# A change to a kernel

A Trainium2 kernel in raw Bass. Each change is traced through the code before it is run; then its result is given, and at the end why.

## The inputs

From the reference program:

~~~python
D_MODEL = 1024
BATCH = 1
SEQ = 256
DEPTH = 1
DEC_BATCH = 1
DEC_SEQ = 2048
PAST_LEN = 256
GRID_W = 64
CONV_DIM = 512
CONV_WIDTH = 31
N_HEADS = 8
QK_NOPE = 64
QK_ROPE = 32
V_DIM = 64
Q_LORA = 256
KV_LORA = 128
N_EXPERTS = 16
EXPERT_FF = 512
EC_FACTOR = 2
ROPE_BASE = 10000.0
Q_BLOCK = 128
EPS = 1e-6
IN_SIZES = (2 * CONV_DIM, Q_LORA, KV_LORA, QK_ROPE, 2 * D_MODEL)
IN_COLS = sum(IN_SIZES)
IN_SPLITS = tuple(int(s) for s in np.cumsum(IN_SIZES)[:-1])
kernel_name = 'hybrid_conformer_mla_ec_moe_diffusion_step'
~~~

The reference program's inputs, by name, type and shape:

~~~text
x_prompt: float32 [1, 256, 1024]
x_sample: float32 [1, 2048, 1024]
cache_ckv: float32 [1, 1, 256, 128]
cache_kpe: float32 [1, 1, 256, 32]
c: float32 [1, 1024]
c_ctx: float32 [1024]
w_ada: float32 [1, 1024, 6144]
b_ada: float32 [1, 6144]
norm1: float32 [1, 1024]
w_in: float32 [1, 1024, 3488]
conv_dw: float32 [1, 31, 512]
conv_dw_b: float32 [1, 512]
conv_ln_g: float32 [1, 512]
conv_ln_b: float32 [1, 512]
w_conv_out: float32 [1, 512, 1024]
q_norm: float32 [1, 256]
w_qb: float32 [1, 256, 768]
kv_norm: float32 [1, 128]
w_kvb: float32 [1, 128, 1024]
w_o_mla: float32 [1, 512, 1024]
w_out: float32 [1, 1024, 1024]
norm2: float32 [1, 1024]
w_router: float32 [1, 1024, 16]
w_e_gate: float32 [1, 16, 1024, 512]
w_e_up: float32 [1, 16, 1024, 512]
w_e_down: float32 [1, 16, 512, 1024]
final_norm: float32 [1024]
~~~

## The kernel

This version passes the check below. Parts that the changes do not touch are left out, as marked.

~~~python
from contextlib import ExitStack
import numpy as np
import concourse.bass as bass
from concourse import mybir
F32 = mybir.dt.float32
F32R = mybir.dt.float32r
BF16 = mybir.dt.bfloat16
U32 = mybir.dt.uint32
ACT = mybir.ActivationFunctionType
ALU = mybir.AluOpType
AX = mybir.AxisListType
P = 128
D = 1024
KD = D // P
# ... lines 15 to 19 left out
BLK = 512
# ... lines 21 to 23 left out
CT = CONV // P
TAPS = 31
PAD = TAPS // 2
H = 8
NOPE, ROPE, DV = 64, 32, 64
HQ = NOPE + ROPE
# ... lines 30 to 41 left out
def wait(eng, sem, value):
    if not isinstance(value, int) or value > 0:
        eng.wait_ge(sem, value)
# ... lines 45 to 49 left out
class Scope:
# ... lines 51 to 53 left out
    def sb(self, name, shape, dt=F32):
        return self.ctx.enter_context(self.nc.sbuf_tensor(f"{self.tag}_{name}", shape, dt))
    def ps(self, name, shape):
        return self.ctx.enter_context(self.nc.psum_tensor(f"{self.tag}_{name}", shape, F32))
# ... lines 58 to 75 left out
def front_phase(nc, t, hT_hi, hT_lo, ident, silu, kept):
# ... lines 77 to 85 left out
    OUT = FRONT_OUT + [(j, b) for j in range(2, J) if KINDS[j] in "mg" for b in range(NBL)]
    AT = {jb: n for n, jb in enumerate(OUT)}
# ... lines 88 to 90 left out
    PO = 3
    with ExitStack() as ctx:
# ... lines 93 to 114 left out
        acc = p.ps("acc", [P, BLK])
# ... lines 116 to 129 left out
        o_done, out_done, a_done, b_done = (p.sem(n) for n in ("o_done", "out_done", "a_done", "b_done"))
# ... lines 131 to 136 left out
        with nc.Block() as block:
# ... lines 138 to 198 left out
            def _(act):
# ... lines 200 to 225 left out
                def take(n):
                    j, b = OUT[n]
                    tok, size = BLOCKS[b]
                    act.wait_ge(o_done, n + 1)
# ... lines 230 to 250 left out
                for q in (0, 2):
                    act.activation(mrow[32 * q:32 * q + 2, :], acc[32 * q:32 * q + 2, :], ACT.Copy).then_inc(half_a, 1)
# ... lines 253 to 264 left out
                for j in range(2, J):
# ... lines 266 to 275 left out
                    elif KINDS[j] in "mg":
# ... lines 277 to 286 left out
            def _(pe):
                def ada_rows(u):
                    k, half = u // 2, u % 2
                    pe.wait_ge(wa_ld[u % 3], 16 * (u // 3) + 16)
                    for i in range(2):
                        q = 2 * half + i
                        mm = pe.matmul(acc[32 * q:32 * q + 2, :], silu[:, k], wa(u)[:, i], start=(k == 0), stop=(k == KD - 1))
# ... lines 294 to 304 left out
                def passes(out, j, b):
                    tok, size = BLOCKS[b]
                    s = j % 2
                    for k in range(KD):
                        for w, h, first, final in ((w_hi, hT_hi, k == 0, False), (w_lo, hT_hi, False, False),
                                                   (w_hi, hT_lo, False, k == KD - 1)):
                            mm = pe.matmul(out[:, 0:size], w[:, s, k, :], h[:, k, tok:tok + size], start=first, stop=final)
                    return mm
                def single(j, b):
# ... lines 314 to 316 left out
                    mm.then_inc(o_done, 1)
                    if b == NBL - 1:
                        pe.wait_ge(o_done, n + 1)
# ... lines 320 to 324 left out
                def row_unit(n):
# ... lines 326 to 329 left out
                    for i in range(2):
                        q = 2 * half + i
                        mm = pe.matmul(acc[32 * q:32 * q + 2, :], silu[:, k], wm[:, n % 2, i], start=(k == 0), stop=(k == KD - 1))
# ... lines 333 to 353 left out
                for j in range(2, J):
# ... lines 355 to 374 left out
                    elif KINDS[j] in "mg":
# ... lines 376 to 380 left out
            def _(dve):
# ... lines 382 to 384 left out
                def normalise(q):
# ... lines 386 to 388 left out
                    dve.reciprocal(rstd[:, q % 2], root[:, q % 2]).then_inc(rstd_done, 1)
# ... lines 390 to 406 left out
                def columns():
                    dve.wait_ge(ada_mm, AU)
                    dve.wait_ge(zero_done, 1)
                    for q in (1, 3):
                        dve.tensor_copy(mrow[32 * q:32 * q + 2, :], acc[32 * q:32 * q + 2, :]).then_inc(half_d, 1)
# ... lines 412 to 442 left out
                def add_rows(g):
                    dve.wait_ge(row_mm, 16 * g + 16)
                    dve.wait_ge(brow_ld, 64 * g + 64)
                    for q in range(4):
                        part = slice(32 * q, 32 * q + 2)
                        dve.tensor_tensor(mrow[part, :], acc[part, :], mrow[part, :], ALU.add).then_inc(row_done, 1)
# ... lines 449 to 466 left out
                for j in range(2, J):
# ... lines 468 to 475 left out
                    elif KINDS[j] in "mg":
# ... lines 477 to 484 left out
def latents_phase(nc, t, V, ident, raw, room, other, wc_hi, wc_lo):
    NBL = len(BLOCKS)
    RING, PO, SA, SD = 2, 5, 4, 2
    TILES = [n // P for _, n in BLOCKS]
    OUT = []
# ... lines 490 to 493 left out
    AT = {o: n for n, o in enumerate(OUT)}
    TAKES, ROPES, STAGED, ROTATED = [], [], [], []
# ... lines 496 to 501 left out
    with ExitStack() as ctx:
# ... lines 503 to 506 left out
        wq_hi, wq_lo = (wc_hi[:, 2 * i:2 * i + 2] for i in range(2))
        wk_hi, wk_lo, wv_hi, wv_lo = (wc_lo[:, 2 + i // 2, i % 2 * 512:(i % 2 + 1) * 512] for i in range(4))
        ckv_hi, ckv_lo = other[:, 0:KEYS], other[:, KEYS:2 * KEYS]
        cos, sin = p.sb("cos", [P, S]), p.sb("sin", [P, S])
        wq, wk, wv = p.sb("wq", [P, 2, 8 * P]), p.sb("wk", [P, H * NOPE]), p.sb("wv", [P, H * DV])
# ... lines 512 to 531 left out
        o_done, taken, turned_done, rope_done, kpe_part = (
            p.sem(n) for n in ("o_done", "taken", "turned_done", "rope_done", "kpe_part"))
        with nc.Block() as block:
            @block.sync
            def _(sp):
                def load(b):
                    tok, n = BLOCKS[b]
                    if b >= RING:
                        sp.wait_ge(qlo_done, b - RING + 1)
                        sp.wait_ge(clo_done, b - RING + 1)
                    sp.dma_start(lat[:, b % RING, :, 0:n], t["misc"][0:3 * P, tok:tok + n].rearrange("(k p) n -> p k n", p=P)
                                 ).then_inc(lat_ld[b % RING], 16)
# ... lines 544 to 558 left out
                load(0)
# ... lines 560 to 564 left out
                load(1)
                sp.dma_start(cos[:], t["cos"]).then_inc(trig_ld, 16)
                sp.dma_start(sin[:], t["sin"]).then_inc(trig_ld, 16)
                for b in range(NB):
                    rows = slice(b * ROPE, (b + 1) * ROPE)
# ... lines 570 to 576 left out
                for b in range(NBL):
                    if b + RING < NBL:
                        load(b + RING)
# ... lines 580 to 596 left out
            def _(act):
# ... lines 598 to 614 left out
                def take(o):
                    b, kind, i = o
                    n = AT[o]
                    act.wait_ge(o_done, n + 1)
                    if kind == "v":
                        act.activation(V[:, :, 4 * b + i, :], po[:, n % PO].rearrange("p (h d) -> p h d", h=H), ACT.Copy
# ... lines 621 to 652 left out
            def _(pe):
                def sums(b):
                    pe.wait_ge(sq_done, b + 1)
                    wait(pe, root_done, 2 * b)
                    for i in range(TILES[b]):
                        cols = slice(i * P, (i + 1) * P)
# ... lines 659 to 671 left out
                def project(o):
# ... lines 673 to 675 left out
                    if n >= PO:
                        before = OUT[n - PO]
                        if before[1] in "rp":
                            pe.wait_ge(turned_done, ROPES.index(before) + 1)
                        else:
                            pe.wait_ge(taken, TAKES.index(before) + 1)
                    if kind == "v":
                        keys = slice((4 * b + i) * P, (4 * b + i + 1) * P)
# ... lines 684 to 686 left out
                    elif kind == "k":
                        keys, m = slice(b * BLK, (b + 1) * BLK), slice(i * P, (i + 1) * P)
# ... lines 689 to 691 left out
                    else:
                        at = {"n": 4 * (i // 2) + i % 2, "r": 4 * i + 2, "p": 4 * i + 3}[kind]
                        m = slice(at * P, (at + 1) * P)
# ... lines 695 to 699 left out
                    mm.then_inc(o_done, 1)
# ... lines 701 to 724 left out
            def _(pool):
# ... lines 726 to 733 left out
                def low(b):
                    tok, n = BLOCKS[b]
                    cols = slice(PAST + tok, PAST + tok + n)
# ... lines 737 to 749 left out
            def _(dve):
                def scales(b):
                    dve.wait_ge(root_done, 2 * b + 2)
                    dve.reciprocal(rstd[:, b, :, 0:TILES[b]], root[:, b, :, 0:TILES[b]]).then_inc(rstd_done, 1)
# ... lines 754 to 771 left out
                def rotate(b, i):
                    o = (b, "r", i)
                    tok, n = BLOCKS[b]
                    s, first, at = ROTATED.index(o), ROPES.index(o), AT[o]
                    dve.wait_ge(o_done, at + 1)
# ... lines 777 to 782 left out
                    cols = slice(tok, tok + n)
                    wait(dve, rope_done, s)
                    dve.tensor_tensor(turned[:, 0], po[:, at % PO], cos[:, cols], ALU.mult).then_inc(turned_done, 1)
                    dve.wait_ge(o_done, at + 2)
                    dve.tensor_tensor(turned[:, 1], po[:, (at + 1) % PO], sin[:, cols], ALU.mult).then_inc(turned_done, 1)
                    dve.wait_ge(turned_done, first + 2)
# ... lines 789 to 796 left out
                    dve.tensor_tensor(wq_lo[:, k], wq[:, k], wq_hi[:, k].bitcast(F32), ALU.subtract).then_inc(wq_done, 1)
                dve.wait_ge(trig_ld, 32)
                for b in range(NBL):
                    if b + 1 < NBL:
                        scales(b + 1)
                        norms(b + 1)
                        low(b + 1)
                    for i in range(2):
                        rotate(b, i)
def attention_phase(nc, t, V, ident, raw, c_ld, room, other, wc_hi, wc_lo, wo_hi, wo_lo):
    NS = 9
    STEPS = [(h, b, c) for h in range(H) for b in range(NB + 1) for c in range(NS if b < NB else 1)]
    G = len(STEPS)
# ... lines 810 to 816 stand in the diff
    FIRST = (0, 4, 1, 2, 3, 5, 6, 7)
    def block_of(g):
        h, b, _ = STEPS[g]
        return BH * h + b
    def is_last(g):
        return g + 1 == G or block_of(g + 1) != block_of(g)
    def first_of(j):
        return PER * (j // BH) + NS * (j % BH)
    def last_of(j):
        return first_of(j) + (NS - 1 if j % BH < NB else 0)
    def joins(g):
        return STEPS[g][2] > 0 or is_last(g)
    ADDS = [0]
    for g in range(G):
# ... lines 831 to 834 left out
    for g in range(G):
        UNITS.append(UNITS[-1] + halves_of(g))
    def turns(m):
        return [j for j in range(1, H * BH) if last_of(j) in (m - 2, m - 1)]
    RING = []
    for m in range(G + 2):
        RING += [("unit", UNITS[m] + half) for half in range(halves_of(m))] if m < G else []
        RING += [("turn", 0)] if m == FIRST_MAX - 1 else []
        RING += [("turn", j) for j in turns(m)] if m % 2 == 0 else []
    BANK, BEFORE, LAST_IN = {}, {}, {}
    for at, entry in enumerate(RING):
        BANK[entry] = at % (MXB + SCB) if at < 3 * (MXB + SCB) else at % MXB
# ... lines 847 to 852 stand in the diff
        p = Scope(nc, ctx, "at")
        q_hi = [room[0:HQ + 1, 0:T], other[0:HQ + 1, 0:T]]
# ... lines 855 to 869 stand in the diff
        k_ld, q_ld, kpe_ld, o_st = p.sem("k_ld"), p.sem("q_ld"), p.sem("kpe_ld"), p.sems("o_st", 2)
        hi_piece, lo_piece, lo_first, kpe_hi, kpe_lo = (p.sem(n) for n in ("hi_piece", "lo_piece", "lo_first", "kpe_hi", "kpe_lo"))
        s_mm, exp_done, pv_mm, sum_mm = (p.sem(n) for n in ("s_mm", "exp_done", "pv_mm", "sum_mm"))
        add_d, add_p = p.sem("add_d"), p.sem("add_p")
        m_mm, red_done = p.sem("m_mm"), p.sem("red_done")
        mfin_done, tr_done, row_done = (p.sem(n) for n in ("mfin_done", "tr_done", "row_done"))
        o_done, const_done = p.sem("o_done"), p.sem("const_done")
# ... lines 877 to 887 stand in the diff
                return raw_k[rows, c], k_hi[u][rows, c], k_lo[u][rows, c]
            c = slice((r - 4) * QC, (r - 3) * QC)
            return raw_q[:, c], q_hi[u][0:HQ, c], q_lo[u][:, c]
        def pieces(b, c):
            if b:
                return PIECES
            return max(2, FIRST.index(((key_tiles(b, c) + 2) * P - 1) // KC) + 1)
        def key_tiles(b, c):
            return 2 * c if b < NB else (PAST + S) // P
        def bank_of(entry):
            at = BANK[entry]
            return mx[:, at] if at < MXB else sc[:, at - MXB]
        def max_bank(m, half):
            return bank_of(("unit", UNITS[m] + half)).rearrange("p (q n) -> p q n", n=256)
        with nc.Block() as block:
            @block.sync
            def _(sp):
                def load_first():
                    for r in FIRST:
                        if r < 4:
                            c = slice(r * KC, (r + 1) * KC)
                            sp.dma_start(raw_k[0:NOPE, c], t["k"][0:NOPE, c]).then_inc(first_ld[r], 16)
                        else:
                            c = slice((r - 4) * QC, (r - 3) * QC)
                            sp.dma_start(raw_q[0:NOPE, c], t["qn"][0:NOPE, c]).then_inc(first_ld[r], 16)
                            sp.dma_start(raw_q[NOPE:HQ, c], t["qr"][0:ROPE, c]).then_inc(first_ld[r], 16)
                def load(h):
                    if h > 1:
                        sp.wait_ge(lo_piece, PIECES * (h - 2) + 4)
                    sp.dma_start(raw_k[0:NOPE, :], t["k"][h * NOPE:(h + 1) * NOPE, :]).then_inc(k_ld, 16)
                    if h > 1:
                        sp.wait_ge(lo_piece, PIECES * (h - 1))
                    sp.dma_start(raw_q[0:NOPE, :], t["qn"][h * NOPE:(h + 1) * NOPE, :]).then_inc(q_ld, 16)
                    sp.dma_start(raw_q[NOPE:HQ, :], t["qr"][h * ROPE:(h + 1) * ROPE, :]).then_inc(q_ld, 16)
                def store(j):
                    h, b = j // BH, j % BH
                    tok, n = BLOCKS[b]
                    sp.wait_ge(o_done, j + 1)
                    for half in range(2):
# ... lines 927 to 929 left out
                        if h < H - 1:
                            sp.dma_start(t["sums"][h:h + 1, at:at + n // 2], o[rows:rows + 1, j % 2, 256:256 + n // 2]
                                         ).then_inc(o_st[j % 2], 16)
                def stored(s, j):
                    blocks = [i for i in range(j + 1) if i % 2 == s]
                    return sum(64 if i < BH * (H - 1) else 32 for i in blocks)
                def load_sums(h):
                    for s in range(2):
                        sp.wait_ge(o_st[s], stored(s, BH * h + BH - 1))
                    sp.dma_start(sums[:], t["sums"][h].rearrange("(p n) -> p n", p=P)).then_inc(sums_ld, 16)
                def store_inverse(h):
                    sp.wait_ge(inv_done, h + 1)
                    sp.dma_start(t["inverse"][h].rearrange("(p n) -> p n", p=P), inverse[:]).then_inc(inv_st, 16)
                def load_conv():
                    sp.wait_ge(lo_piece, PIECES * (H - 1))
                    sp.wait_ge(kpe_lo, 1)
                    for s in range(2):
                        sp.dma_start(raw[:, s * 2 * D:(s + 1) * 2 * D].rearrange("p (k n) -> p k n", k=CT),
                                     t["conv"][:, s * BLK:(s + 1) * BLK].rearrange("(k p) n -> p k n", p=P)).then_inc(c_ld[s], 16)
                sp.dma_start(raw_k[NOPE:HQ, :], t["kpe"]).then_inc(kpe_ld, 16)
                load_first()
                for h in range(H):
                    if h + 1 < H:
                        if h == 0:
                            sp.wait_ge(lo_first, PIECES)
                            sp.wait_ge(kpe_lo, 1)
                        load(h + 1)
                    if h == H - 1:
                        load_conv()
                    for b in range(BH):
                        store(BH * h + b)
                        if h and b == 1:
                            store_inverse(h - 1)
                    if h < H - 1:
                        load_sums(h)
                for s in range(2):
                    sp.wait_ge(o_st[s], stored(s, BH * H - 1))
                sp.wait_ge(inv_st, 16 * (H - 1))
            @block.scalar
            def _(act):
                def split(h, r, rows=slice(0, NOPE)):
                    if h == 0:
                        act.wait_ge(first_ld[r], 16 if r < 4 else 32)
                    elif r < 4:
                        act.wait_ge(k_ld, 16 * h)
                    else:
                        act.wait_ge(q_ld, 32 * h)
                    src, hi, _ = piece(h % 2, r, rows)
                    act.activation(hi, src, ACT.Copy).then_inc(hi_piece, 1)
                def take_out(j):
                    if j >= BH * (H - 1):
                        return
                    act.wait_ge(sum_mm, j + 1)
                    wait(act, o_st[j % 2], 64 * (j // 2))
                    act.activation(o[:, j % 2], acc[:, j % 2], ACT.Copy).then_inc(o_done, 1)
                act.wait_ge(kpe_ld, 16)
                for r in FIRST:
                    split(0, r, slice(0, HQ))
                act.activation(k_hi[1][NOPE:HQ, :], raw_k[NOPE:HQ, :], ACT.Copy).then_inc(kpe_hi, 1)
                for g, (h, b, c) in enumerate(STEPS):
                    n = BLOCKS[b][1]
                    for k in range(2):
                        act.wait_ge(s_mm, 2 * g + k + 1)
                        if g >= NW:
                            act.wait_ge(pv_mm, g - NW + 1)
# ... lines 995 to 1016 stand in the diff
            def _(pool):
                for i, r in enumerate(FIRST):
                    pool.wait_ge(hi_piece, i + 1)
                    src, hi, lo = piece(0, r, slice(0, HQ))
                    pool.tensor_tensor(lo, src, hi.bitcast(F32), ALU.subtract).then_inc(lo_first, 1)
                pool.wait_ge(lo_first, PIECES)
                pool.wait_ge(kpe_hi, 1)
                pool.tensor_tensor(k_lo[1][NOPE:HQ, :], raw_k[NOPE:HQ, :], k_hi[1][NOPE:HQ, :].bitcast(F32), ALU.subtract
                                   ).then_inc(kpe_lo, 1)
                pool.wait_ge(kpe_lo, 1)
                for g, (h, b, c) in enumerate(STEPS):
                    if (h, g % PER) in SPLITS:
                        i = SPLITS.index((h, g % PER))
                        pool.wait_ge(w_hi_done, i + 1)
                        hi, lo = weight(i)
                        pool.tensor_tensor(lo, wraw[:], hi.bitcast(F32), ALU.subtract).then_inc(w_lo_done, 1)
                    if not joins(g):
                        continue
                    j, n = block_of(g), BLOCKS[b][1]
# ... lines 1036 to 1040 left out
                    if is_last(g) and c == 0:
                        pool.tensor_copy(part[:, j % 2, 1, 0:n], w[:, g % NW, 1, 0:n]).then_inc(add_p, 1)
                    else:
                        before = w[:, (g - 1) % NW, 1, 0:n] if c == 1 else part[:, j % 2, 1, 0:n]
                        pool.tensor_tensor(part[:, j % 2, 1, 0:n], before, w[:, g % NW, 1, 0:n], ALU.add).then_inc(add_p, 1)
            @block.tensor
            def _(pe):
                def scores(g):
                    h, b, c = STEPS[g]
                    u, (tok, n) = h % 2, BLOCKS[b]
                    if c == 0:
                        pe.wait_ge(row_done, block_of(g) + 1)
                        if b == 0 and h:
                            pe.wait_ge(lo_piece, PIECES * h)
                            if h == 1:
                                pe.wait_ge(kpe_lo, 1)
                    if h == 0 and b < 2:
                        pe.wait_ge(lo_first, pieces(b, c))
                    for k in range(2):
                        tile = 2 * g + k
                        if tile < SCB:
                            pe.wait_ge(red_done, LAST_UNIT[tile] + 1)
                        else:
                            pe.wait_ge(exp_done, tile - SCB + 1)
                        keys = slice((key_tiles(b, c) + k) * P, (key_tiles(b, c) + k + 1) * P)
                        bank = sc[:, tile % SCB, 0:n]
                        pe.matmul(bank, k_hi[u][:, keys], q_hi[u][:, tok:tok + n], start=True, stop=False)
                        pe.matmul(bank, k_lo[u][:, keys], q_hi[u][0:HQ, tok:tok + n], start=False, stop=False)
                        mm = pe.matmul(bank, k_hi[u][0:HQ, keys], q_lo[u][:, tok:tok + n], start=False, stop=True)
                        mm.then_inc(s_mm, 1)
# ... lines 1071 to 1074 left out
                def turn_max(j):
                    bank_free(("turn", j))
                    pe.wait_ge(mfin_done, j + 1)
                    for q in range(BLOCKS[j % BH][1] // P):
                        mm = pe.transpose(bank_of(("turn", j))[0:1, q * P:(q + 1) * P], mfin[:, j % 2, q:q + 1], ident[:])
                    mm.then_inc(tr_done, 1)
                def max_products(m):
                    h, b, c = STEPS[m]
                    u, tok = h % 2, BLOCKS[b][0]
                    k0 = key_tiles(b, c) * P
                    pe.wait_ge(hi_piece, PIECES * h + (PIECES if h else pieces(b, c)))
                    if h == 1 and b == 0 and c == 0:
                        pe.wait_ge(kpe_hi, 1)
                    for half in range(halves_of(m)):
                        bank_free(("unit", UNITS[m] + half))
                        for i in range(2):
                            at = tok + (2 * half + i) * P
                            mm = pe.matmul(max_bank(m, half)[:, i, :], q_hi[u][0:HQ, at:at + P], k_hi[u][0:HQ, k0:k0 + 256],
                                           start=True, stop=True)
                        mm.then_inc(m_mm, 1)
                def values(g):
                    h, b, c = STEPS[g]
                    j, n = block_of(g), BLOCKS[b][1] // 2
                    pe.wait_ge(exp_done, 2 * g + 2)
                    if c == 0:
                        wait(pe, o_done, j - 1)
                    for k in range(2):
                        for half in range(2):
                            mm = pe.matmul(acc[half * DV:(half + 1) * DV, j % 2, 0:n], V[:, h, key_tiles(b, c) + k, :],
                                           w[:, g % NW, k, half * n:(half + 1) * n],
                                           start=(c == 0 and k == 0), stop=(is_last(g) and k == 1), skip_group_check=True)
                    mm.then_inc(pv_mm, 1)
                    if is_last(g):
                        pe.wait_ge(add_d, ADDS[g + 1])
                        pe.wait_ge(add_p, ADDS[g + 1])
                        for k in range(2):
                            for half in range(2):
                                mm = pe.matmul(acc[half * DV:(half + 1) * DV, j % 2, 256:256 + n], ones[:],
                                               part[:, j % 2, k, half * n:(half + 1) * n],
                                               start=(k == 0), stop=(k == 1), skip_group_check=True)
                        mm.then_inc(sum_mm, 1)
                pe.wait_ge(const_done, 3)
# ... lines 1117 to 1137 stand in the diff
            def _(dve):
                def split(h, r, rows=slice(0, NOPE)):
                    dve.wait_ge(hi_piece, PIECES * h + r + 1)
                    src, hi, lo = piece(h % 2, r, rows)
                    dve.tensor_tensor(lo, src, hi.bitcast(F32), ALU.subtract).then_inc(lo_piece, 1)
# ... lines 1143 to 1155 stand in the diff
                    dve.wait_ge(tr_done, j + 1)
                    dve.tensor_scalar(q_hi[j // BH % 2][HQ:HQ + 1, tok:tok + n], bank_of(("turn", j))[0:1, 0:n], -1.0, None, ALU.mult
                                      ).then_inc(row_done, 1)
                def add(g):
                    h, b, c = STEPS[g]
                    j, n = block_of(g), BLOCKS[b][1]
                    if not joins(g):
                        return
                    dve.wait_ge(exp_done, 2 * g + 1)
                    if c < 2:
                        wait(dve, sum_mm, j - 1)
                    else:
                        dve.wait_ge(add_d, ADDS[g])
                    if is_last(g) and c == 0:
                        dve.tensor_copy(part[:, j % 2, 0, 0:n], w[:, g % NW, 0, 0:n]).then_inc(add_d, 1)
                    else:
                        before = w[:, (g - 1) % NW, 0, 0:n] if c == 1 else part[:, j % 2, 0, 0:n]
                        dve.tensor_tensor(part[:, j % 2, 0, 0:n], before, w[:, g % NW, 0, 0:n], ALU.add).then_inc(add_d, 1)
                def invert(h):
                    dve.wait_ge(sums_ld, 16 * h + 16)
                    wait(dve, inv_st, 16 * h)
                    dve.reciprocal(inverse[:], sums[:]).then_inc(inv_done, 1)
                def divide(j):
# ... lines 1179 to 1189 stand in the diff
                for m in range(FIRST_MAX):
# ... lines 1191 to 1211 stand in the diff
                            invert(h - 1)
                        if i % PER in AT and h + 1 < H:
# ... lines 1214 to 1220 stand in the diff
    M = D // P
    NBL = len(BLOCKS)
    RING, GRING, MRING = 6, 4, 3
    with ExitStack() as ctx:
        p = Scope(nc, ctx, "mx")
        c, mixed = raw[:, 0:4 * D].rearrange("p (s k n) -> p s k n", s=2, k=CT), p.sb("mixed", [P, MRING, BLK])
        csum, sq = p.sb("csum", [P, 2, BLK]), p.sb("sq", [P, CT, BLK])
        o, inv = p.sb("o", [P, CT, BLK]), p.sb("inv", [P, CT, BLK])
        c_hi, c_lo = p.sb("c_hi", [P, CT, BLK], F32R), p.sb("c_lo", [P, CT, BLK], F32R)
        o_hi, o_lo = p.sb("o_hi", [P, CT, BLK], F32R), p.sb("o_lo", [P, CT, BLK], F32R)
        gates, pm = p.sb("gates", [P, GRING, BLK]), p.sb("pm", [P, M, BLK])
        root, rstd = raw[:, 4 * D:4 * D + BLK], p.sb("rstd", [P, BLK])
        w1_raw = p.sb("w1_raw", [P, D])
# ... lines 1234 to 1250 left out
        def wait_o(eng, by_pool, first, b, k):
            if b == 0 and k >= 2:
                eng.wait_ge(first, k - 1)
# ... lines 1254 to 1261 left out
        with nc.Block() as block:
            @block.sync
            def _(sp):
# ... lines 1265 to 1269 left out
                def load_o(b):
# ... lines 1271 to 1276 left out
                    for h in range(H - 1):
# ... lines 1278 to 1320 left out
            def _(pool):
# ... lines 1322 to 1324 left out
                def low(b, x, hi, lo, high, done, used):
                    n = BLOCKS[b][1]
                    wait(pool, mm_done, used)
                    for k in range(2 if b == 0 and lo is o_lo else CT):
                        pool.wait_ge(high, CT * b + k + 1)
                        pool.tensor_tensor(lo[:, k, 0:n], x[:, k, 0:n], hi[:, k, 0:n].bitcast(F32), ALU.subtract).then_inc(done, 1)
                def scale(b):
                    n = BLOCKS[b][1]
                    pool.wait_ge(o_ld, 16 * b + 16)
                    pool.wait_ge(inv_ld, 16 * (H - 1) * (b + 1))
# ... lines 1335 to 1409 left out
            def _(dve):
# ... lines 1411 to 1425 left out
                def first_o():
                    dve.wait_ge(o_ld, 16)
                    dve.wait_ge(inv_ld, 16 * (H - 1))
# ... lines 1429 to 1439 left out
                def deviation(b):
# ... lines 1441 to 1443 left out
                    dve.reciprocal(rstd[:, 0:n], root[:, 0:n]).then_inc(rstd_done, 1)
# ... lines 1445 to 1455 left out
                for i in range(2 * M * NBL):
# ... lines 1457 to 1461 left out
                    if b + 1 < NBL:
                        if r == 5 + late:
                            center(b + 1)
                        elif r == 13 + late // 2:
# ... lines 1466 to 1469 left out
            def _(pe):
# ... lines 1471 to 1493 left out
                for i in range(2 * M * NBL):
# ... lines 1495 to 1499 left out
                    if b + 1 < NBL:
                        if r == 4 + late:
                            means(b + 1)
                        elif r == 11 + late // 2:
                            variances(b + 1)
                    wait(pe, gated, i - RING + 1)
                    cols = slice(m * P, (m + 1) * P)
                    w, x = ((wo_hi, wo_lo), (o_hi, o_lo)) if r < M else ((wc_hi, wc_lo), (c_hi, c_lo))
                    for k in range(CT):
                        if r == 0:
                            wait_o(pe, o_lo_done, first_low, b, k)
                        elif r == M:
# ... lines 1512 to 1516 left out
def out_phase(nc, t, tab, pos, ident, raw, m_ld, w1_hi, w1_lo):
# ... lines 1518 to 1521 left out
    with ExitStack() as ctx:
        p = Scope(nc, ctx, "op")
        affT = p.sb("affT", [E, T])
        wraw = p.sb("wraw", [P, 2, D])
# ... lines 1526 to 1545 left out
        raw_at = [wraw[:, 0], wraw[:, 1], y[:, 0], y[:, 1], hT[:, 0].rearrange("p k n -> p (k n)"),
                  hT[:, 1].rearrange("p k n -> p (k n)")]
        w_ld, wr_ld = p.sems("w_ld", KD - W1), p.sem("wr_ld")
# ... lines 1549 to 1568 left out
        same, before, ones = k.sb("same", [P, P]), k.sb("before", [P, P]), k.sb("ones", [P, P])
        same_b = wraw[:, 0, 0:P // 2].bitcast(BF16)
# ... lines 1571 to 1604 left out
        with nc.Block() as block:
            @block.sync
            def _(sp):
# ... lines 1608 to 1613 left out
                for k in range(KD - W1):
                    if k == 2:
                        load_m(1, 1)
                    sp.dma_start(raw_at[k], t["w_out"][(W1 + k) * P:(W1 + k + 1) * P, :]).then_inc(w_ld[k], 16)
# ... lines 1618 to 1628 left out
                for dst, src in ((bits, "rank_bits"), (same, "rank_same"), (before, "rank_before"), (group0, "rank_group0"),
# ... lines 1630 to 1664 left out
            def _(act):
# ... lines 1666 to 1670 left out
                for k in range(KD - W1):
                    act.wait_ge(w_ld[k], 16)
# ... lines 1673 to 1752 left out
            def _(dve):
# ... lines 1754 to 1773 left out
                def normed(j, u, s):
# ... lines 1775 to 1777 left out
                    dve.reciprocal(rstd[:, u:u + 1], root[:, u:u + 1]).then_inc(rstd_done, 1)
# ... lines 1779 to 1781 left out
                def largest(i):
                    dve.wait_ge(lg_done, i + 1)
                    dve.tensor_reduce(top[:], lg, AX.X, ALU.max, negate=True).then_inc(top_done, 1)
                def affinities(i):
                    dve.wait_ge(ex_done, 2 * i + 2)
                    wait(dve, aff_done, 2 * i)
                    dve.reciprocal(einv[:], esum[:]).then_inc(einv_done, 1)
# ... lines 1789 to 1793 left out
                def rank_round(r, src, dst, best, where):
                    cols = slice(8 * r, 8 * r + 8)
# ... lines 1796 to 1915 left out
                for n, compare in ((n_gt, ALU.is_gt), (n_ge, ALU.is_ge)):
                    tail_step(over[:], aff4[:], low[:, 0:1].bitcast(F32), None, compare, op=dve.tensor_scalar)
                    tail_step(n[:], over[:], AX.X, ALU.add, op=dve.tensor_reduce)
# ... lines 1919 to 1939 left out
                tail_step(groups[:], reached, AX.X, ALU.add, op=dve.tensor_reduce)
                tail_step(begun[:], begins, AX.X, ALU.max, op=dve.tensor_reduce)
# ... lines 1942 to 1945 left out
            def _(pe):
# ... lines 1947 to 2038 left out
                pe.matmul(eq_before, before[:], n_eq[:], start=True, stop=False, skip_group_check=True)
                pe.matmul(eq_before, same[:], cum_eq[:], start=False, stop=True, skip_group_check=True).then_inc(sums_done, 1)
                pe.wait_ge(tail, 15)
                pe.matmul(off_sum, before[:], take[:], start=True, stop=False, skip_group_check=True)
# ... lines 2043 to 2046 left out
def moe_phase(nc, t, tab, pos, ident):
# ... lines 2048 to 2054 left out
    with ExitStack() as ctx:
# ... lines 2056 to 2068 left out
        py, y3 = p.ps("py", [P, 2, D]), p.ps("y3", [P, QD])
# ... lines 2070 to 2105 left out
        with nc.Block() as block:
            @block.sync
            def _(sp):
# ... lines 2109 to 2113 left out
                def load(e, u, first, last):
                    for m in range(M):
                        q = M * e + m
                        if first and m == 2:
                            load_gates()
                        if not (first and m < 2):
                            sp.wait_ge(glo_done, q - 1)
                        sp.dma_start(raw_gu[:, m % 2], t["w_gate_up"][bass.ds(q, 1)].rearrange("o p g k n -> (o p) g k n")
                                     ).then_inc(gu_ld[m % 2], 16)
                        if not first:
                            sp.wait_ge(d_mm, q - 3)
                        sp.dma_start(raw_d[:, m], t["w_down"][bass.ds(q * P, P), :]).then_inc(d_ld[m], 16)
                pairs(sp, load)
# ... lines 2127 to 2138 left out
            def _(pool):
# ... lines 2140 to 2182 left out
                def expert(e, u, first, last):
                    for m in range(M):
# ... lines 2185 to 2189 left out
                        if m == 1 and not first:
# ... lines 2191 to 2193 left out
                        if isinstance(e, int) and M * e + m < 6:
                            for ahead in range(2):
                                look_up(4 + 2 * (M * e + m) + ahead)
# ... lines 2197 to 2213 left out
            def _(act):
# ... lines 2215 to 2235 left out
                def expert(e, u, first, last):
                    for m in range(M):
# ... lines 2238 to 2241 left out
                        if not (first and m < 2):
# ... lines 2243 to 2270 left out
            def _(dve):
# ... lines 2272 to 2284 left out
                def x_lo_part(e, i, half, u):
                    at0, n = SL[i]
                    dve.wait_ge(xhi_done, 6 * e + 2 * i + half + 1)
                    part = (slice(None), u, slice(4 * half, 4 * half + 4), slice(at0, at0 + n))
# ... lines 2289 to 2300 left out
                def normed(n):
# ... lines 2302 to 2306 left out
                    dve.reciprocal(rstd[:, u:u + 1], root[:, u:u + 1]).then_inc(rstd_done, 1)
# ... lines 2308 to 2315 left out
                def expert(e, u, first, last):
                    for m in range(M):
# ... lines 2318 to 2331 left out
                        if not (first and m < 2):
# ... lines 2333 to 2339 left out
                        if m == 0 and not first:
# ... lines 2341 to 2361 left out
                dve.reciprocal(rstd_l[:], root_l[:]).then_inc(zrstd_done, 1)
# ... lines 2363 to 2371 left out
            def _(pe):
# ... lines 2373 to 2396 left out
                def expert(e, u, first, last):
                    for m in range(M):
                        q, slot = M * e + m, m % 2
                        pe.wait_ge(glo_done, q + 1)
                        for g in range(2):
                            if m == 0:
                                pe.wait_ge(xlo_done, 6 * e + 6)
                            elif m > 1 and not last:
# ... lines 2405 to 2417 left out
                        if not (first and m == 0):
                            pe.wait_ge(hlo_done, q)
                            pe.wait_ge(dlo_done, q)
                            if m == 1 and not first:
# ... lines 2422 to 2427 left out
                        if not (first and m == 0):
# ... lines 2429 to 2438 left out
def program(nc, t, upto=99):
    with ExitStack() as ctx:
# ... lines 2441 to 2449 left out
        with ExitStack() as hold:
# ... lines 2451 to 2454 left out
            with ExitStack() as split:
                room = split.enter_context(nc.sbuf_tensor("room", [P, 2 * T + 2 * KEYS], F32R))
                wc_hi = split.enter_context(nc.sbuf_tensor("wc_hi", [P, CT, D], F32R))
                wc_lo = split.enter_context(nc.sbuf_tensor("wc_lo", [P, CT, D], F32R))
                wo_hi, wo_lo = (room[:, i * CT * D:(i + 1) * CT * D].rearrange("p (k d) -> p k d", d=D) for i in range(2))
                with ExitStack() as values:
                    V = values.enter_context(nc.sbuf_tensor("V", [P, H, KEYS // P, DV], F32))
                    latents_phase(nc, t, V, ident, raw, room, other, wc_hi, wc_lo)
                    if upto <= 3: return
                    attention_phase(nc, t, V, ident, raw, c_ld, room, other, wc_hi, wc_lo, wo_hi, wo_lo)
                if upto <= 4: return
                mix_phase(nc, t, raw, c_ld, m_ld, wc_hi, wc_lo, wo_hi, wo_lo, w1_hi, w1_lo)
# ... lines 2467 to 2469 left out
SCRATCH = {
    "mod": [2, ADA], "gates": [2 * D, T], "misc": [4 * P, T], "conv": [CONV, T],
    "qn": [H * NOPE, T], "qr": [H * ROPE, T], "k": [H * NOPE, KEYS], "kpe": [ROPE, KEYS], "o": [H * DV, T],
    "sums": [H, T], "inverse": [H, T], "ranked": [S * E, 2], "mixed": [D, T], "x2": [T, D], "h2": [T, D],
}
def rotary_constants():
    half = ROPE // 2
# ... lines 2477 to 2481 left out
    first = d % half < half // 2
    partner = np.where(first, d + half // 2, d - half // 2)
    sign = np.where(first, -1.0, 1.0).astype(np.float32)[:, None]
# ... lines 2485 to 2496 left out
def laid_out(i):
# ... lines 2498 to 2509 left out
    w_qb = i["w_qb"][0].reshape(2, P, H, HQ).transpose(1, 0, 2, 3)
# ... lines 2511 to 2515 left out
    w_kvb = i["w_kvb"][0].reshape(P, H, NOPE + DV)
    w_gate_up = np.stack([i["w_e_gate"][0], i["w_e_up"][0]]).reshape(2, E, KD, P, FF // P, P)
    w_gate_up = w_gate_up.transpose(1, 4, 3, 0, 2, 5).reshape(E * FF // P, P, 2, KD, P)
    a = {
# ... lines 2520 to 2522 left out
        "w_q": np.concatenate(w_q, -1), "w_k": w_kvb[:, :, 0:NOPE].reshape(P, H * NOPE),
        "conv_norm": np.stack([i["conv_ln_g"][0], i["conv_ln_b"][0]]).reshape(2, CT, P).transpose(2, 0, 1),
        "w_conv_out": i["w_conv_out"][0].reshape(CT, P, D).transpose(1, 0, 2),
        "w_o": i["w_o_mla"][0].reshape(CT, P, D).transpose(1, 0, 2),
# ... lines 2527 to 2529 left out
        "w_v": w_kvb[:, :, NOPE:].reshape(P, H * DV),
# ... lines 2531 to 2564 left out
~~~

## The check

Each version is built for the chip and then run in the instruction-level simulator with its race detector on. The run must end, and the outputs must be finite and agree with the reference within bounds. A version can fail by a data race, a semaphore race, a deadlock, NaN or inf, wrong values, a read of memory that it has not written, or a refusal by the build. The simulator fills memory that was never written with NaN and refuses most reads of bytes that still belong to an earlier tile.

## Change 1, to the kernel above

~~~diff
--- before.py
+++ after.py
@@ -810,7 +810,7 @@
     PER = G // H
     BH = NB + 1
     LA, FIRST_MAX, SCB, MXB = 12, NS + 1, 3, 3
-    NW = 4
+    NW, QUAD = 6, 4
     PIECES = 8
     KC, QC = KEYS // 4, T // 4
     AT = {4 + 5 * r // 2: r for r in range(PIECES)}
@@ -847,6 +847,15 @@
         BEFORE[entry] = LAST_IN.get(BANK[entry])
         LAST_IN[BANK[entry]] = entry
     LAST_UNIT = [max(n for (kind, n), at in BANK.items() if kind == "unit" and at == MXB + k) for k in range(SCB)]
+    def ahead(g):
+        if g == 0:
+            return range(FIRST_MAX, LA)
+        return range(LA if g == 1 else g + LA, min(g + LA + 1, G))
+    def grouped(g):
+        return range(max(g - 2, 0), g + QUAD - 2) if g >= 0 else ()
+    def taken_early(g):
+        j = block_of(g)
+        return j + 2 < H * BH and (first_of(j + 2) + 2) // QUAD == (g + 2) // QUAD
     def adds_over(g):
         return ADDS[g + 1] if joins(g) else ADDS[g + 2]
     with ExitStack() as ctx:
@@ -855,15 +864,14 @@
         q_lo = [room[0:HQ, T:2 * T], p.sb("q_lo1", [HQ, T], F32R)]
         k_hi = [room[0:HQ + 1, 2 * T:2 * T + KEYS], other[0:HQ + 1, T:T + KEYS]]
         k_lo = [room[0:HQ, 2 * T + KEYS:2 * T + 2 * KEYS], p.sb("k_lo1", [HQ, KEYS], F32R)]
-        wraw = p.sb("wraw", [P, D])
+        wraw = p.sb("wraw", [P, BLK])
         sums, inverse = p.sb("sums", [P, T // P]), p.sb("inverse", [P, T // P])
-        divisor = p.sb("divisor", [P, 256])
         raw_k, raw_q = raw[0:HQ, 0:KEYS], raw[0:HQ, KEYS:KEYS + T]
         w = p.sb("w", [P, NW, 2, BLK])
         part = p.sb("part", [P, 2, 2, BLK])
         ones = p.sb("ones", [P, DV])
         o = p.sb("o", [P, 2, BLK])
-        mpart, mfin = p.sb("mpart", [P, 2, 4, NS]), p.sb("mfin", [P, 2, 4])
+        mpart, mfin = p.sb("mpart", [P, 4, NS]), p.sb("mfin", [P, 2, 4])
         sc = p.ps("sc", [P, SCB, BLK])
         mx = p.ps("mx", [P, MXB, BLK])
         acc = p.ps("acc", [P, 2, BLK])
@@ -877,11 +885,12 @@
         first_ld = p.sems("first_ld", PIECES)
         sums_ld, inv_done, inv_st, div_done = (p.sem(n) for n in ("sums_ld", "inv_done", "inv_st", "div_done"))
         w_ld, w_hi_done, w_lo_done = p.sem("w_ld"), p.sem("w_hi_done"), p.sem("w_lo_done")
-        SPLITS = [(h, 30) for h in range(1, 5)] + [(H - 1, 6 + 6 * k) for k in range(CT)]
-        LOADS = [(h, l - 4) for h, l in SPLITS]
+        SPLITS = [(h, l) for h in range(1, 5) for l in (24, 30)] + [(H - 1, 4 + 3 * k) for k in range(2 * CT)]
+        LOADS = [(h, l - 2) for h, l in SPLITS]
         def weight(i):
-            hi, lo = (wc_hi, wc_lo) if i < CT else (wo_hi, wo_lo)
-            return hi[:, i % CT], lo[:, i % CT]
+            hi, lo = (wc_hi, wc_lo) if i < 2 * CT else (wo_hi, wo_lo)
+            c = slice(i % 2 * BLK, (i % 2 + 1) * BLK)
+            return hi[:, i // 2 % CT, c], lo[:, i // 2 % CT, c]
         def piece(u, r, rows):
             if r < 4:
                 c = slice(r * KC, (r + 1) * KC)
@@ -995,22 +1004,21 @@
                             act.wait_ge((add_d, add_p)[k], adds_over(g - NW))
                         act.activation(w[:, g % NW, k, 0:n], sc[:, (2 * g + k) % SCB, 0:n], ACT.Exp, scale=SM_SCALE
                                        ).then_inc(exp_done, 1)
-                    if g % 2:
-                        for before in (g - 3, g - 2):
-                            if before >= 0 and is_last(before):
-                                take_out(block_of(before))
+                    for before in grouped(g - 3 if g % QUAD == 3 else g - QUAD if g % QUAD == 0 else -1):
+                        if is_last(before) and taken_early(before) == (g % QUAD == 3):
+                            take_out(block_of(before))
                     l = g % PER
                     if l in AT and h + 1 < H:
                         split(h + 1, AT[l])
                     if (h, l) in LOADS:
                         i = LOADS.index((h, l))
                         wait(act, w_lo_done, i)
-                        act.dma_start(wraw[:], t["w_conv_out" if i < CT else "w_o"][:, i % CT]).then_inc(w_ld, 16)
+                        act.dma_start(wraw[:], t["w_conv_out" if i < 2 * CT else "w_o"][:, i // 2 % CT, i % 2 * BLK:(i % 2 + 1) * BLK]).then_inc(w_ld, 16)
                     if (h, l) in SPLITS:
                         i = SPLITS.index((h, l))
                         act.wait_ge(w_ld, 16 * i + 16)
                         act.activation(weight(i)[0], wraw[:], ACT.Copy).then_inc(w_hi_done, 1)
-                for g in (G - 2, G - 1):
+                for g in range(G - QUAD - 2, G):
                     if is_last(g):
                         take_out(block_of(g))
             @block.gpsimd
@@ -1117,21 +1125,16 @@
                 for m in range(FIRST_MAX):
                     max_products(m)
                 turn_max(0)
-                for g in range(0, G, 2):
-                    scores(g)
-                    for m in (g + LA,) if g else range(FIRST_MAX, LA):
-                        if m < G:
+                for g in range(0, G, QUAD):
+                    for i in range(g, g + QUAD):
+                        scores(i)
+                        for m in ahead(i):
                             max_products(m)
-                    if g:
-                        for j in turns(g + LA):
-                            turn_max(j)
-                    scores(g + 1)
-                    for m in (g + 1 + LA,) if g else range(LA, LA + 2):
-                        if m < G:
-                            max_products(m)
-                    if g:
-                        values(g - 2)
-                        values(g - 1)
+                        if i and i % 2 == 0:
+                            for j in turns(i + LA):
+                                turn_max(j)
+                    for i in range(max(g - 2, 0), g + QUAD - 2):
+                        values(i)
                 values(G - 2)
                 values(G - 1)
             @block.vector
@@ -1143,13 +1146,15 @@
                 def reduce_max(m):
                     h, b, c = STEPS[m]
                     halves, s = halves_of(m), block_of(m) % 2
+                    if c == 0:
+                        wait(dve, mfin_done, block_of(m))
                     for half in range(halves):
                         dve.wait_ge(m_mm, UNITS[m] + half + 1)
-                        dve.tensor_reduce(mpart[:, s, 2 * half:2 * half + 2, c], max_bank(m, half), AX.X, ALU.max
+                        dve.tensor_reduce(mpart[:, 2 * half:2 * half + 2, c], max_bank(m, half), AX.X, ALU.max
                                           ).then_inc(red_done, 1)
                     if is_last(m):
                         dve.wait_ge(red_done, UNITS[m + 1])
-                        dve.tensor_reduce(mfin[:, s, 0:2 * halves], mpart[:, s, 0:2 * halves, 0:c + 1], AX.X, ALU.max
+                        dve.tensor_reduce(mfin[:, s, 0:2 * halves], mpart[:, 0:2 * halves, 0:c + 1], AX.X, ALU.max
                                           ).then_inc(mfin_done, 1)
                 def write_row(j):
                     tok, n = BLOCKS[j % BH]
@@ -1179,11 +1184,11 @@
                     dve.wait_ge(sum_mm, j + 1)
                     first = BH * (H - 1)
                     dve.wait_ge(o_done, j)
-                    dve.reciprocal(divisor[:], acc[:, j % 2, 256:512]).then_inc(div_done, 1)
-                    dve.wait_ge(div_done, j - first + 1)
                     before = [i for i in range(j) if i % 2 == j % 2]
                     wait(dve, o_st[j % 2], sum(64 if i < first else 32 for i in before))
-                    dve.tensor_tensor(o[:, j % 2, 0:256], acc[:, j % 2, 0:256], divisor[:], ALU.mult).then_inc(o_done, 1)
+                    dve.reciprocal(o[:, j % 2, 256:512], acc[:, j % 2, 256:512]).then_inc(div_done, 1)
+                    dve.wait_ge(div_done, j - first + 1)
+                    dve.tensor_tensor(o[:, j % 2, 0:256], acc[:, j % 2, 0:256], o[:, j % 2, 256:512], ALU.mult).then_inc(o_done, 1)
                 dve.memset(ones[:], 1.0).then_inc(const_done, 1)
                 for u in range(2):
                     dve.memset(k_hi[u][HQ:HQ + 1, :].bitcast(F32), 1.0).then_inc(const_done, 1)
@@ -1191,21 +1196,20 @@
                     reduce_max(m)
                 write_row(0)
                 for g in range(0, G, 2):
-                    for m in (g + LA,) if g else range(FIRST_MAX, LA):
-                        if m < G:
-                            reduce_max(m)
+                    for m in ahead(g):
+                        reduce_max(m)
                     if g:
                         for j in turns(g + LA):
                             write_row(j)
                     for i in (g - 2, g - 1):
                         if i >= 0:
                             add(i)
-                    for m in (g + 1 + LA,) if g else range(LA, LA + 2):
-                        if m < G:
-                            reduce_max(m)
-                    for i in (g - 2, g - 1):
-                        if i >= PER * (H - 1) and is_last(i):
-                            divide(block_of(i))
+                    for m in ahead(g + 1):
+                        reduce_max(m)
+                    if g % QUAD == 0:
+                        for i in range(g - QUAD - 2, g - 2):
+                            if i >= PER * (H - 1) and is_last(i):
+                                divide(block_of(i))
                     for i in (g, g + 1):
                         h = STEPS[i][0]
                         if i % PER == 12 and h:
@@ -1214,7 +1218,7 @@
                             split(h + 1, AT[i % PER])
                 add(G - 2)
                 add(G - 1)
-                for i in (G - 2, G - 1):
+                for i in range(G - QUAD - 2, G):
                     if is_last(i):
                         divide(block_of(i))
 def mix_phase(nc, t, raw, c_ld, m_ld, wc_hi, wc_lo, wo_hi, wo_lo, w1_hi, w1_lo):
~~~

### Trace

1. Hunks in order.
- `NW` 4→6, new `QUAD = 4`: slots of `w`.
- New `ahead`, `grouped`, `taken_early`: index helpers.
- `wraw` [P, D]→[P, BLK]; `divisor` removed; `mpart` loses its slot dimension.
- `SPLITS`/`LOADS`/`weight`: 16 half-row pieces, loaded 2 steps ahead instead of 4.
- ACT loop: `take_out` is called at `g % 4` of 3 or 0; DMA slices halved; tail range widened.
- PE loop: four `scores`, then four `values`.
- DVE: `reduce_max` waits on `mfin_done`; `divide` uses `o[:, j % 2, 256:512]`; `divide` calls move to every fourth step.

2. Sizes. Blocks below `NB` have `NS = 9` steps of two key tiles, and `key_tiles` gives tile (PAST+S)//P to the last block, so 18 tiles = 2304 = 256 + 2048. S = 2048 in blocks of 512 gives NB = 4, BH = 5, PER = 4·9+1 = 37, G = 296 = 74·4. Every quad is full: the last PE group is 292, running `values(290..293)`, then 294 and 295 follow. No step is skipped.

3. `ahead`. ahead(0) = 10, 11; ahead(1) = 12, 13; ahead(2) = 14; ahead(295) is empty. This is the removed expressions' order on both PE and DVE. Turns follow the even unit, as in `RING`, so the `BANK` assignment still matches issue order.

4. `mpart`. Does block j overwrite values that block j−1 still needs? At c == 0, `wait(dve, mfin_done, block_of(m))` requires j finished final reductions. For j = 1 it waits for 1. The final reduction itself waits for `red_done` at `UNITS[m + 1]`. Closed.

5. `w` with six slots. exp(g) waits `pv_mm >= g-5`, so values(g−6) is done, and the adds named by `adds_over(g - 6)`. PE group 112 needs exps up to 114 (tile 2·115+1 waits `exp_done` 229, the first half of 114). exp(114) needs values(108), and group 108 ran values(106..109). That chain moves.

6. `divide`. The `o_st` wait now precedes the reciprocal, which writes the upper half of `o`, so the old sums in that half have been stored. `div_done` orders the product after the reciprocal, and `o_done >= j` orders it after the earlier writers. On the Vector engine a read after a write needs such a semaphore, by the Trainium skill's VectorE page. `divisor` has no remaining reader in the printed lines.

7. Weight pieces. For i = 8, `i // 2 % CT` = 0 and column half 0 of `w_o`; for i = 15, row 3, half 1. All 16 pieces are covered once. Load i waits `w_lo_done >= i`; pool waits `w_hi_done` before that, so both readers of `wraw` are finished. `wo_hi` lies in `room`, used by head 6; its first write follows exp(270) or later, whose `s_mm` comes after every head 6 matmul. Closed.

8. Early take-outs. For h = 0, block 3 ends at 35 and block 5 starts at 37; 37//4 = 9 and 39//4 = 9, so it is early. It is taken at step 39, as 39 % 4 = 3 and grouped(36) = 34..37. exp(39) needs scores(39), issued before values(34..37), and values(33), done in group 32. `values(37)` waits `o_done >= 4`, which step 39 supplies. That wait is satisfied.

9. Late take-outs. A block not taken early is taken at the step g % 4 = 0 after its group. Does any ACT instruction before that step depend on it? Consider the one-step last block of head h−1, j = 5h−1, ending at 37h−1. Its group is 4·((37h+1)//4), and its take-out is at that plus 4, which is 37h+5 − (h+1) % 4.
- h = 1: step 40; h = 2: step 76; h = 3: step 116; h = 4: step 152.

The ACT body at l = 4 contains `split(h + 1, AT[l])`, since AT[4] = 0. That is step 41, 78, 115, 152 for the same heads. For h = 4 the take-out precedes the split in the body. For h = 3 the split comes one step earlier than the take-out.

10. What split(4, 0) at step 115 needs. r = 0 gives `act.wait_ge(k_ld, 16 * h)` with h = 4, so 64. `k_ld` is raised by 16 in each `load(h)`, h = 1, 2, 3, 4, so 64 needs `load(4)`. On SP, `load(h + 1)` opens iteration h = 3, after iteration 2 has finished `store(10)` … `store(14)` and `load_sums(2)`. `store(14)` begins with `sp.wait_ge(o_done, 15)`. `o_done` for j < 35 is raised only by ACT's `take_out(j)`; DVE's `divide` starts at j = 35.

11. Is take_out(14) truly not earlier? last_of(14) = 74 + 36 = 110. At step 115, grouped(112) = 110..113 contains 110, but only blocks with `taken_early` true are taken. first_of(16) = 111 + 9 = 120; 122//4 = 30, and 112//4 = 28: false. At step 112, grouped(108) = 106..109 does not contain 110. Steps 113 and 114 get grouped(-1), empty. So the first call is at step 116, behind the split on the same in-order queue.

12. The cycle: ACT waits at step 115 for `k_ld` 64; SP waits in `store(14)` for `o_done` 15; take_out(14) stands after ACT's wait. The ScalarE queue is strict FIFO by the Trainium skill's PSUM page, so ACT cannot pass the split. In the old code block 14 was taken at odd step 113, ahead of 115, which fits the passing version. No timing choice avoids the cycle.

13. Weighing. The other changed accesses traced close on printed waits. The circular wait at head 3 is certain on every schedule; no printed line suggests a race or build refusal before it. The forecast is that the run stops with ACT at step 115.

Verdict before the run: it deadlocks (chance of passing: 3 in 100).

### Result

The version deadlocked.

~~~text
DeadlockException: Deadlock detected!
simulate(): machine quiescent with 16 timeline(s) still parked — deadlock:
  Core 0: ACT waits for SP, SP waits for ACT.
  The program has branches, so an instruction said to be still to come may never run.
  Core 0: ACT is stuck at I-8110 (Activation, kernel.py:987): at_k_ld (Sem197) is 48 and must be >= 64. SP I-6919 (DMACopy, kernel.py:926) would add 16, but comes 6 instructions after I-6911, where SP is stuck; 3 more instructions would add to it.
  Core 0: SP is stuck at I-6911 (DMACopy, kernel.py:937): at_o_
~~~

## Trying a fix

Steps 9 to 12 found it: ACT, stuck at at_k_ld 48 of 64, is split(4, 0) at step 115; SP, stuck on a cut-off at_o_ name, likely o_done in store(14), needs take_out(14) at step 116. The splits must start one step later.

~~~diff
--- before.py
+++ after.py
@@ -814,5 +814,5 @@
     PIECES = 8
     KC, QC = KEYS // 4, T // 4
-    AT = {4 + 5 * r // 2: r for r in range(PIECES)}
+    AT = {5 + 5 * r // 2: r for r in range(PIECES)}
     FIRST = (0, 4, 1, 2, 3, 5, 6, 7)
     def block_of(g):
~~~

The previous head's last take-out falls at 37h + 5 - (h + 1) % 4, never after l = 5, and stands before the split in the body. ACT and DVE share AT, so both move. The last piece falls at l = 22; PE needs all pieces at l = 25, in a group starting no earlier than 22, whose first scores are already issued. Heads after 3 have not run, so a hidden fault there remains the main risk. Chance of passing: 87 in 100.

The patched version passed the check.

The run confirms that the cycle at head 3 is gone and that later heads finish; the patched version was not run on a chip. The patch cures the fault and adds no wait. It gives up one step of slack before the l = 25 need, at all heads. "The splits must start one step later" is too strong: issuing `load(4)` ahead of `store(14)` would also break the cycle.

## Why change 1 failed

The deciding rule comes from the code and the Trainium skill's PSUM page: ScalarE's queue is strict FIFO, so a wait must not stand ahead of the instruction that leads to its own increment. Before the change, the odd-step `take_out` at 113 protected `split(4, 0)`. A chip would hang too, since the same waits would never be met; it was not run there.

The trace in hindsight. The trace's forecast was right, and by the true cause. Steps 9 to 12 decided it, and their numbers hold when recounted.

Step 7 is false in a number and in the clause that leans on it: "its first write follows exp(270) or later". With `CT` = 4 the first `w_o` piece is i = 8, which is `SPLITS` entry (7, 4), step 259 + 4 = 263. Nor does the `s_mm` of exp(263) come after every head 6 matmul: PE group 260 issues `scores(260..263)` before `values(258)`, and exp(263) waits only for values up to 257. The conclusion survives, as `values` does not read `room`, and head 6, which ends at step 258, has all its `scores` and `max_products` issued before `scores(263)`.

The deadlock left the rest of the change unsettled. The patched version keeps that rest, as only the constant in `AT` moved, and it passed in the simulator. That run does not test each hunk alone.

To carry over. When a change regroups the step at which one in-order engine frees a result, recompute that step for every head against the same engine's later waits on loads that another queue issues behind the store of that result; here only head 3 had the split ahead of the take-out.
